# A change to a kernel

A Trainium2 kernel in raw Bass. Each change is traced through the code before it is run; then its result is given, and at the end why.

## The inputs

From the reference program:

~~~python
D_MODEL = 1024
BATCH = 1
SEQ = 256
DEPTH = 2
ATTN_WIDTH = D_MODEL // 2
RNN_WIDTH = D_MODEL - ATTN_WIDTH
DIFF_HEAD_DIM = 64
N_DIFF_HEADS = ATTN_WIDTH // (2 * DIFF_HEAD_DIM)
V_HEAD_DIM = 2 * DIFF_HEAD_DIM
ROT_DIM = DIFF_HEAD_DIM // 4
ROPE_THETA = 500000.0
LRU_BLOCK = 64
N_LRU_BLOCKS = RNN_WIDTH // LRU_BLOCK
CONV_WIDTH = 4
LRU_C = 8.0
D_FF = 4 * D_MODEL
PLE_DIM = 256
Q_BLOCK = 128
EPS = 1e-6
IN_WIDTH = 3 * ATTN_WIDTH + 2 * RNN_WIDTH
DEPTH_2 = 4
N_MIXERS = 3
N_A = (DEPTH_2 + 2) // 3
N_B = (DEPTH_2 + 1) // 3
N_C = DEPTH_2 // 3
N_HEADS = 16
HEAD_DIM = D_MODEL // N_HEADS
D_FF_2 = ((8 * D_MODEL // 3 + 127) // 128) * 128
ROT_DIM_2 = HEAD_DIM // 4
NEG = -1e30
MOBA_BLOCK = 256
MOBA_TOPK = 3
MOBA_Q_CHUNK = 32
MLA_Q_RANK = 384
MLA_KV_RANK = 256
MLA_NOPE = 64
MLA_ROPE = 32
MLA_V = 64
MLA_IN = MLA_Q_RANK + MLA_KV_RANK + MLA_ROPE
_drawn_inputs = setup_inputs
def setup_inputs(seed=0):
    out = dict(first_inputs(seed))
    for name, value in second_inputs(seed + 1).items():
        if name != "x":
            out[name + "_2"] = value
    return out
def setup_inputs(seed=0):
    import zlib
    import numpy as np
    out = dict(_drawn_inputs(seed))
    spreads = {}
    factors = {'lam_q': 3.231,
     'b_gate_a': 8.0,
     'b_gate_x': 8.0,
     'g_ple': 6.744,
     'norm_ffn1_2': 4.065,
     'norm_ffn2_2': 4.866,
     'mla_q_norm_2': 8.0,
     'mla_kv_norm_2': 8.0,
     'final_norm_2': 2.783}
    for name, (base, spread) in spreads.items():
        noise = np.random.default_rng([zlib.crc32(name.encode()), seed]).standard_normal(out[name].shape)
        drawn = base * np.exp(spread * noise) if base else spread * noise
        out[name] = __import__('jax').numpy.asarray(drawn.astype(out[name].dtype))
    for name, factor in factors.items():
        out[name] = (out[name] * factor).astype(out[name].dtype)
    return out
~~~

## The kernel

This version passes the check below. Parts that the changes do not touch are left out, as marked.

~~~python
import math
from contextlib import ExitStack
import numpy as np
import concourse.bass as bass
from concourse import mybir
P = 128
SEQ, D = 256, 1024
TT = SEQ // P
# ... lines 9 to 14 stand in the diff
PAIRS_A = D_FF_A // SEQ
PAIRS_B = D_FF_B // SEQ
HEADS, HD = 16, 64
# ... lines 18 to 21 left out
EPS = 1e-6
# ... lines 23 to 26 left out
CHUNKS_MIX_A, CHUNKS_PLE = 14, 5
CHUNKS_MLP, CHUNKS_FFN = 2 * PAIRS_A, 3 * PAIRS_B
CHUNKS_MIX_B = {"stick": 16, "moba": 16, "mla": 12}
N_CHUNKS = (DEPTH_A * (CHUNKS_MIX_A + CHUNKS_MLP + CHUNKS_PLE)
            + DEPTH_B * 2 * CHUNKS_FFN + sum(CHUNKS_MIX_B[m] for m in MIXERS))
# ... lines 32 to 41 stand in the diff
        self.known, self.take = known, take
        self.sems, self.count, self.marks = {}, {}, {}
# ... lines 44 to 48 left out
    def sig(self, name, key, by=1):
        sem = self.sem(name)
        self.count[name] += by
        assert (name, key) not in self.marks, (name, key)
        self.marks[name, key] = self.count[name]
        return sem, by
    def when(self, name, key):
        return self.sem(name), 1 if self.known is None else self.known[name, key]
# ... lines 57 to 69 left out
def write(nc, known, stream, x, pT, positions, gains, gains_T, lam_qk, lru_cols, gates, consts, out):
# ... lines 71 to 74 left out
    with ctx:
        def sb(name, shape, dt=f32):
            return ctx.enter_context(nc.sbuf_tensor(name, shape, dt))
        S = Signals(known, lambda name: ctx.enter_context(nc.semaphore(name)))
        sig, when = S.sig, S.when
        raw = sb("raw", [P, RAW, CH])
        w_hi = sb("w_hi", [P, SPLIT, CH], f32r)
        w_lo = sb("w_lo", [P, SPLIT, CH], f32r)
        h = sb("h", [P, TT, D])
        xn = sb("xn", [P, TT, D])
        xT = sb("xT", [P, KT, 2, SEQ], f32r)
        cat = sb("cat", [P, KT, 2, SEQ], f32r)
        big = sb("big", [P, 10256])
        gain = sb("gain", [P, D])
        gain_T = sb("gain_T", [P, N_NORMS + 1, KT])
        rb_diag = sb("rb_diag", [P, 2 * SEQ])
        rb, diag = rb_diag[:, 0:SEQ], rb_diag[:, SEQ:2 * SEQ]
        cst = sb("cst", [P, C_END])
        ropeA = sb("ropeA", [P, 2, SEQ])
# ... lines 94 to 96 left out
        acc = ctx.enter_context(nc.psum_tensor("acc", [P, 4, 512], f32))
        tb = ctx.enter_context(nc.psum_tensor("tb", [P, 4, 512], f32))
# ... lines 99 to 101 left out
        def cut(at, *shape):
            n = int(np.prod(shape))
            v = big[:, at:at + n]
            if len(shape) == 2:
                return v.rearrange("p (a b) -> p a b", a=shape[0])
            if len(shape) == 3:
                return v.rearrange("p (a b c) -> p a b c", a=shape[0], b=shape[1])
            return v
# ... lines 110 to 132 left out
        ss, ms, rms, r0, r1, r2, rstd = [small[:, 2 * i:2 * i + 2] for i in range(7)]
        mx, nmx, sm, rs = [small[:, 16 + 32 * i:48 + 32 * i].rearrange("p (m t) -> p m t", t=2) for i in range(4)]
        lam = small[:, 144:146]
        sp8, sp8n = small[:, 146:154], small[:, 154:162]
        t8a, t8b = small[:, 162:170], small[:, 170:178]
        s8 = [small[:, 178 + 8 * i:186 + 8 * i] for i in range(6)]
        cf = small[:, 226:228]
        first_rstd, ss2 = small[:, 238:240], small[:, 240:242]
        row_scale = small[:, 236:238]
        dots = small[:, 228:232]
        dexp = small[:, 232:236]
        def split_hi(act, c, j=0, i=0):
            k = c + j
            if isinstance(i, int) and k + RAW * i >= N_CHUNKS:
                return
            act.wait_ge(raw_full[k % RAW], 16 * (k // RAW + 1) + 16 * i)
            if k >= SPLIT:
                act.wait_ge(chunk_used, k - SPLIT + 1 + RAW * i)
            act.activation(w_hi[:, k % SPLIT, :], raw[:, k % RAW, :], ACT.Copy).then_inc(hi_done, 1)
        def split_lo(dve, c, j=0, i=0):
            k = c + j
            if isinstance(i, int) and k + RAW * i >= N_CHUNKS:
                return
# ... lines 156 to 161 stand in the diff
            pool.tensor_tensor(w_lo[:, k % SPLIT, :], raw[:, k % RAW, :], w_hi[:, k % SPLIT, :],
                               ALU.subtract).then_inc(lo_done, 1)
        def used(eng, k, i=0):
# ... lines 165 to 171 stand in the diff
                order.sort(key=lambda step: step[1])
            for f, kt in order:
                at = kt * width + f * m
                hi, lo = w_hi[:, s, at:at + m], w_lo[:, s, at:at + m]
# ... lines 176 to 184 left out
                yield
        def columns(pe, *args, **kw):
# ... lines 187 to 199 stand in the diff
                    between[step]()
                a_hi = src(kt)[:, 0, t * P:(t + 1) * P]
                a_lo = src(kt)[:, 1, t * P:(t + 1) * P]
                if before_last is not None and (t, nn, kt) == (TT - 1, n - 1, 0):
# ... lines 204 to 210 left out
                if acc_done is not None and kt == kts - 1 and (t, nn) != (1, 1):
                    last.then_inc(*sig("acc_done", (acc_done, t, nn)))
# ... lines 213 to 219 left out
        def h_ready(eng, n, t, half):
            eng.wait_ge(*when("h_new", (n, t, half)))
# ... lines 222 to 231 left out
        def flip_lower(pe, n):
            def before_last():
                h_ready(pe, following(n), 1, 0)
                for t in range(TT):
                    flip(pe, following(n), t, 0)
            return before_last if n + 1 != N_NORMS - 1 else None
        def norm_pe(pe, n, last_kind):
            if last_kind is None:
                for t in range(TT):
                    flip(pe, n, t, 0)
            if last_kind == "ple":
                h_ready(pe, n, 1, 1)
# ... lines 244 to 256 stand in the diff
                h_ready(act, n, t, 1)
                to = xn[:, t, :] if n != BRIDGE + 1 else cut(4096 + D * t, D)
                act.activation(to, h[:, t, :], ACT.Square, accum_out=ss[:, t:t + 1]).then_inc(*sig("sumsq", (n, t)))
            if n == BRIDGE + 1:
                for t in range(TT):
                    act.wait_ge(*when("gained", t))
                    act.activation(cut(4096 + D * (2 + t), D), xn[:, t, :], ACT.Square,
                                   accum_out=ss2[:, t:t + 1]).then_inc(*sig("sumsq", (BRIDGE, t)))
                act.wait_ge(*when("meansq", BRIDGE))
                act.activation(rms, ms, ACT.Sqrt).then_inc(*sig("root", BRIDGE))
            act.wait_ge(*when("meansq", n))
            act.activation(rms, ms, ACT.Sqrt).then_inc(*sig("root", n))
        def spread_act(act, n, kind):
            if kind not in ("mlp", "ple", "end"):
                act.wait_ge(*when("spread", n))
                act.activation(rb, acc[:, 3, 0:SEQ] if kind == "ffn" else tb[:, 3, 0:SEQ], ACT.Copy).then_inc(*sig("rb", n))
        def spread(pe, n, to=tb[:, 3, 0:SEQ]):
            pe.wait_ge(*when("diag", n))
            pe.matmul(to, every, diag, start=True, stop=True).then_inc(*sig("spread", n))
        def newton(dve, root, mean, a, b, out_, key):
            dve.wait_ge(*when("root", key))
            dve.reciprocal(a, root).then_inc(*sig("own", (key, "rc")))
            dve.wait_ge(*when("own", (key, "rc")))
            dve.tensor_tensor(b, a, a, ALU.mult).then_inc(*sig("own", (key, "sq")))
            dve.wait_ge(*when("own", (key, "sq")))
            dve.tensor_tensor(b, b, mean, ALU.mult).then_inc(*sig("own", (key, "xm")))
            dve.wait_ge(*when("own", (key, "xm")))
            dve.tensor_scalar(b, b, -0.5, 1.5, ALU.mult, ALU.add).then_inc(*sig("own", (key, "nt")))
            dve.wait_ge(*when("own", (key, "nt")))
            dve.tensor_tensor(out_, b, a, ALU.mult).then_inc(*sig("own", (key, "rstd")))
            dve.wait_ge(*when("own", (key, "rstd")))
        def x_low(dve, n, b):
            dve.wait_ge(*when("x_hi", (n, b)))
            for kt in (2 * b, 2 * b + 1):
                last = dve.scalar_tensor_tensor(xT[:, kt, 1, :], tb[:, b, (kt % 2) * SEQ:(kt % 2 + 1) * SEQ],
                                                gain_T[:, n, kt:kt + 1], xT[:, kt, 0, :], ALU.mult, ALU.subtract)
            last.then_inc(*sig("x_lo", (n, b)))
        def norm_dve(dve, n, last_kind):
            for b in range(0 if last_kind is None else 1, 4):
                x_low(dve, n, b)
        def factor_dve(dve, n, kind):
            if n == BRIDGE + 1:
                for t in range(TT):
                    dve.wait_ge(*when("sumsq", (n, t)))
                dve.tensor_scalar(ms, ss, 1.0 / D, EPS, ALU.mult, ALU.add).then_inc(*sig("meansq", BRIDGE))
                newton(dve, rms, ms, r0, r1, first_rstd, BRIDGE)
                dve.tensor_tensor(r2, first_rstd, first_rstd, ALU.mult).then_inc(*sig("own", "bridge0"))
                for t in range(TT):
                    dve.wait_ge(*when("sumsq", (BRIDGE, t)))
                dve.wait_ge(*when("own", "bridge0"))
                dve.tensor_tensor(ss2, ss2, r2, ALU.mult).then_inc(*sig("own", "bridge1"))
                dve.wait_ge(*when("own", "bridge1"))
                dve.tensor_scalar(ms, ss2, 1.0 / D, EPS, ALU.mult, ALU.add).then_inc(*sig("meansq", n))
                newton(dve, rms, ms, r0, r1, rstd, n)
                dve.tensor_tensor(rstd, rstd, first_rstd, ALU.mult).then_inc(*sig("own", "bridge2"))
                dve.wait_ge(*when("own", "bridge2"))
            else:
                for t in range(TT):
                    dve.wait_ge(*when("sumsq", (n, t)))
                dve.tensor_scalar(ms, ss, 1.0 / D, EPS, ALU.mult, ALU.add).then_inc(*sig("meansq", n))
                newton(dve, rms, ms, r0, r1, rstd, n)
            if kind == "mlp":
                dve.tensor_tensor(row_scale, rstd, rstd, ALU.mult).then_inc(*sig("own", (n, "scale")))
                dve.wait_ge(*when("own", (n, "scale")))
            if kind == "ffn":
                dve.tensor_scalar(row_scale, rstd, 0.5, None, ALU.mult).then_inc(*sig("own", (n, "scale")))
                dve.wait_ge(*when("own", (n, "scale")))
            if kind == "ple":
# ... lines 325 to 339 stand in the diff
            a = dst.shape[1]
            return dve.tensor_tensor(dst, src, rb.unsqueeze(1).to_broadcast([P, a, SEQ]), ALU.mult)
        def x_ready(pe, n):
# ... lines 343 to 348 stand in the diff
        def residual(dve, n, c_last, scale=None):
            for nn in range(2):
                for t in range(TT):
                    if (t, nn) == (1, 1):
                        if n + 1 != N_NORMS - 1:
                            x_low(dve, n + 1, 0)
                        used(dve, c_last)
                    else:
                        dve.wait_ge(*when("acc_done", (c_last, t, nn)))
                    hv = h[:, t, nn * 512:(nn + 1) * 512]
                    dve.scalar_tensor_tensor(hv, acc[:, 2 * t + nn, :], 1.0 if scale is None else scale[:, t:t + 1], hv,
                                             ALU.mult, ALU.add).then_inc(*sig("h_new", (n + 1, t, nn)))
        def repeat(eng, turns, last_phase, body, at=0):
            apart = 1 if last_phase else 0
            with eng.Fori(at, turns - apart) as i:
# ... lines 364 to 372 stand in the diff
            order = [(f, kt) for f in range(2) for kt in range(KT)]
            if after is not None:
# ... lines 375 to 446 left out
        def ffn_pe(pe, f, c, n):
# ... lines 448 to 452 left out
            def turn(i, first=False):
                for j in range(2):
# ... lines 455 to 461 left out
                    if first and j == 0:
                        pe.wait_ge(*when("rb", n))
                    pe.wait_ge(hid_lo, base + 1 + j + 2 * i)
                    down(pe, c + 4 + 3 * j, j, i, first=first and j == 0)
# ... lines 466 to 472 stand in the diff
                used(act, c + j, i)
                if k:
                    act.wait_ge(hid_p, bg + k + 2 * i)
                act.activation(two(f_bg), up_part(k or None, 0, 1), ACT.Copy).then_inc(hid_b, 1)
# ... lines 477 to 479 left out
            def low_up(k, j, i=0):
# ... lines 481 to 483 left out
                act.activation(two(f_bu), up_part(k, 1, 1), ACT.Copy).then_inc(hid_b, 1)
            def hidden(k, i=0):
                act.wait_ge(hid_t, base + 1 + k + 2 * i)
                act.activation(hid[:, k % 2, :, 0, :], two(f_hid), ACT.Copy).then_inc(hid_hi, 1)
# ... lines 488 to 504 left out
        def ffn_dve(dve, f, c, n):
# ... lines 506 to 539 left out
            def turn(i):
                for j in range(2):
# ... lines 542 to 546 left out
                    split_lo(dve, c, 3 + 3 * j + SPLIT, i)
                    hidden_lo(j + 1, i)
                    if j == 0 or not (isinstance(i, int) and i == LAST_TURN):
# ... lines 550 to 556 stand in the diff
            if kind in ("mlp", "ffn"):
                HT[kind, l], BG[kind, l], BB[kind, l] = at
                at[0] += PAIRS_A if kind == "mlp" else PAIRS_B
                at[1] += 0 if kind == "mlp" else PAIRS_B
                at[2] += PAIRS_A if kind == "mlp" else 2 * PAIRS_B
        def ple_pe(pe, l, c, n):
            for j in range(4):
                pe.wait_ge(*when("x_lo", (n, j)))
                rows(pe, c + j, acc_tn, lambda kt: xT[:, 2 * j + kt, :, :], 2, 2, j == 0, j == 3,
                     view=wide, acc_done=("gate", c) if j == 3 else None,
                     before_last=(lambda: flip(pe, n, 1, 1)) if j == 0 else None)
            pe.wait_ge(*when("p_lo", l))
            rows(pe, c + 4, lambda t, nn: tb[:, 2 * nn + t, :], lambda kt: cat[:, 6 + kt, :, :], 2, 2, True, True, view=wide,
                 acc_done=c + 4, before_last=flip_lower(pe, n))
        def ple_act(act, l, c, n):
            act.wait_ge(*when("p_in", l))
            act.activation(cat[:, 6:8, 0, :], p_in, ACT.Copy).then_inc(*sig("p_hi", l))
# ... lines 574 to 576 left out
            for nn in range(2):
                for t in range(TT):
# ... lines 579 to 582 left out
                    act.activation(xn[:, t, nn * 512:(nn + 1) * 512], acc[:, 2 * t + nn, :], ACT.Sigmoid,
                                   scale=rstd[:, t:t + 1]).then_inc(*sig("gate", (l, t, nn)))
        def ple_dve(dve, l, c, n):
# ... lines 586 to 589 left out
            for nn in range(2):
                for t in range(TT):
# ... lines 592 to 597 left out
                    g, hv = xn[:, t, nn * 512:(nn + 1) * 512], h[:, t, nn * 512:(nn + 1) * 512]
                    dve.tensor_tensor(g, tb[:, 2 * nn + t, :], g, ALU.mult).then_inc(*sig("own", ("ple", l, t, nn)))
                    dve.wait_ge(*when("own", ("ple", l, t, nn)))
                    dve.tensor_tensor(hv, hv, g, ALU.add).then_inc(*sig("h_new", (following(n), t, nn)))
# ... lines 602 to 653 left out
            def add(t, nn):
                hv = h[:, t, nn * 512:(nn + 1) * 512]
                dve.tensor_tensor(hv, acc_tn(t, nn), hv, ALU.add).then_inc(*sig("h_new", (n + 1, t, nn)))
# ... lines 657 to 683 left out
        PLAN = {"moba": plan(True, 24, 6), "stick": plan(False, 22, 6)}
# ... lines 685 to 713 left out
            def product(self, e, u, after=None):
                pe, i = self.pe, self.i
                if u == 0:
                    if e >= 3:
                        fed_taken(pe, self.kind, i, e - 3 if e < 5 else e - 2)
                    if e % 3 == 2:
                        self.at = self.v_by_steps(e)
                    else:
                        o = fed_bank(e)
                        self.at = columns_by_steps(pe, self.c + e, lambda f: o[:, f * SEQ:(f + 1) * SEQ],
                                                   2, KT, SEQ, after=after)
                next(self.at, None)
                if u == UNITS - 1:
                    next(self.at, None)
# ... lines 728 to 775 left out
            dve.tensor_tensor(b, b, cos, ALU.mult).then_inc(*sig("own", ("turn", i, e)))
# ... lines 777 to 889 left out
                    dve.tensor_reduce(mx[:, pair, 1], tb[:, 0:2, P:CAUSAL], AX.X, ALU.max).then_inc(*sig("own", ("mx", i, p)))
# ... lines 891 to 1009 left out
                    dve.tensor_scalar(L, z_banks(p), 0.0, None, ALU.max).then_inc(*sig("own", ("l", i, p)))
# ... lines 1011 to 1015 left out
                    dve.scalar_tensor_tensor(L, L, scale, e, ALU.mult, ALU.add).then_inc(*sig("own", ("m", i, p)))
# ... lines 1017 to 1252 left out
                dve.tensor_tensor(raw_ss, tb[:, k, 0:2], rstd2, ALU.mult).then_inc(*sig("own", ("lat_ss", i, k)))
# ... lines 1254 to 1256 left out
                dve.tensor_tensor(rk, s8[5][:, two_], rstd, ALU.mult).then_inc(*sig("own", ("lat_rk", i, k)))
# ... lines 1258 to 1265 left out
            dve.tensor_tensor(rstd2, rstd, rstd, ALU.mult).then_inc(*sig("own", ("rstd2", i)))
# ... lines 1267 to 1298 left out
        X0, X1, G0, Q0, K0, G1, Q1, K1, V0, V1, Y0, Y1, O0, O1 = range(CHUNKS_MIX_A)
# ... lines 1300 to 1313 left out
        def mix_a_pe(pe, l, c, n):
            def product(j, between={}, after=None):
                o = A_BANK[j]
                for u, _ in enumerate(columns_by_steps(pe, c + j, lambda f: o[:, f * SEQ:(f + 1) * SEQ], 2, KT, SEQ, after=after)):
                    if u in between:
                        between[u]()
# ... lines 1320 to 1361 left out
            def out_rows(j, between={}, **kw):
                at_ = 2 * ((j - Y0 + 2) % 4)
# ... lines 1364 to 1371 stand in the diff
            pe.wait_ge(*when("conv", (l, 3)))
            pe.wait_ge(*when("gates_in", l))
# ... lines 1374 to 1417 left out
        def mix_a_act(act, l, c, n):
# ... lines 1419 to 1422 left out
            def exps(hd):
# ... lines 1424 to 1426 left out
                for u in range(2):
                    m, dst = 2 * hd + u, probs[:, 2 * (hd % 2) + u, :]
                    act.activation(dst[:, 0:P], tb[:, u, 0:P], ACT.Exp, bias=nmx[:, m, 0:1], scale=HD ** -0.5,
                                   accum_out=sm[:, m, 0:1])
                    last = act.activation(dst[:, P:CAUSAL], tb[:, u, P:CAUSAL], ACT.Exp, bias=nmx[:, m, 1:2],
                                          scale=HD ** -0.5, accum_out=sm[:, m, 1:2])
                last.then_inc(*sig("exps", ("a", l, hd)))
            def flip_copy(hd):
# ... lines 1435 to 1437 left out
                act.activation(att_T[:, 0:CAUSAL], tb[:, 2, 0:CAUSAL], ACT.Copy).then_inc(*sig("flip_out", ("a", l, hd)))
            def values(j):
                used(act, c + j)
                g = j - V0
                for t in range(TT):
                    last = act.activation(a_v[:, t, g * SEQ:(g + 1) * SEQ], A_BANK[j][:, t * SEQ:(t + 1) * SEQ], ACT.Copy,
                                          scale=rstd[:, t:t + 1])
                last.then_inc(*sig("v_out", ("a", l, g)))
            def squares(hd):
                act.wait_ge(*when("o_out", (l, hd)))
                for t in range(TT):
                    last = act.activation(a_dump[:, 2 * hd + t, :], a_o[:, t, hd * P:(hd + 1) * P], ACT.Square,
                                          accum_out=s8[2][:, 2 * hd + t:2 * hd + t + 1])
                last.then_inc(*sig("o_sq", (l, hd)))
            def root(g):
                act.wait_ge(*when("o_ms", (l, g)))
                act.activation(s8[1][:, 4 * g:4 * g + 4], s8[0][:, 4 * g:4 * g + 4], ACT.Sqrt)\
                   .then_inc(*sig("root", ("a", l, g)))
            def cat_high(g):
# ... lines 1457 to 1465 stand in the diff
            raw_copy(K0)
            split_hi(act, c, K0 + SPLIT)
# ... lines 1468 to 1471 left out
            act.wait_ge(*when("gates", (l, 1)))
            for t in range(4):
# ... lines 1474 to 1479 stand in the diff
            last.then_inc(*sig("own_act", ("th", l)))
            act.wait_ge(*when("own_act", ("th", l)))
            act.activation(a_r[:, :, :], a_a[:, :, :], ACT.Square).then_inc(*sig("decay", l))
# ... lines 1483 to 1485 left out
            act.activation(a_th[:, :, :], a_th[:, :, :], ACT.Sqrt).then_inc(*sig("lru_root", l))
            raw_copy(Q1)
            act.wait_ge(*when("a_taken", (l, G0)))
# ... lines 1489 to 1518 left out
        def mix_a_dve(dve, l, c, n):
# ... lines 1520 to 1531 left out
            def conv(t):
                dve.wait_ge(*when("a_taken", (l, X0 if t < 2 else X1)))
                for k_ in range(4):
                    src = a_x[:, t, k_:k_ + SEQ]
                    w = par[:, L_CONV + 4 * k_ + t:L_CONV + 4 * k_ + t + 1]
                    if k_ == 0:
                        ins = dve.tensor_scalar(a_xc[:, t, :], src, w, par[:, L_CONVB + t:L_CONVB + t + 1], ALU.mult, ALU.add)
                    else:
                        dve.wait_ge(*when("own", ("cv", l, t, k_ - 1)))
                        ins = dve.scalar_tensor_tensor(a_xc[:, t, :], src, w, a_xc[:, t, :], ALU.mult, ALU.add)
# ... lines 1542 to 1546 left out
                dve.tensor_reduce(mx[:, pair, 1], tb[:, 0:2, P:CAUSAL], AX.X, ALU.max).then_inc(*sig("own", ("mx", "a", l, hd)))
                dve.wait_ge(*when("own", ("mx", "a", l, hd)))
                dve.tensor_scalar(nmx[:, pair, :], mx[:, pair, :], -(HD ** -0.5), None, ALU.mult).then_inc(*sig("top", ("a", l, hd)))
            def weights(hd):
# ... lines 1551 to 1558 left out
                dve.scalar_tensor_tensor(p1[:, P:CAUSAL], p1[:, P:CAUSAL], cf[:, 1:2], p0[:, P:CAUSAL], ALU.mult,
                                         ALU.add).then_inc(*sig("weights", ("a", l, hd)))
# ... lines 1561 to 1566 left out
            def sub_norm(g):
# ... lines 1568 to 1570 left out
                dve.tensor_scalar(s8[0][:, four], s8[2][:, four], 1.0 / P, EPS, ALU.mult, ALU.add).then_inc(*sig("o_ms", (l, g)))
                newton(dve, s8[1][:, four], s8[0][:, four], s8[3][:, four], s8[4][:, four], s8[5][:, four], ("a", l, g))
                for hd in (2 * g, 2 * g + 1):
                    for t in range(TT):
                        o = a_o[:, t, hd * P:(hd + 1) * P]
                        last = dve.tensor_scalar(o, o, s8[5][:, 2 * hd + t:2 * hd + t + 1], None, ALU.mult)
                last.then_inc(*sig("o_normed", (l, g)))
            def cat_low(g):
# ... lines 1579 to 1585 stand in the diff
            conv(1)
# ... lines 1587 to 1592 stand in the diff
            take(G0)
            split_lo(dve, c, G0 + SPLIT)
# ... lines 1595 to 1599 left out
            dve.tensor_tensor(a_i[:, :, :], a_i[:, :, :], a_xc[:, :, :], ALU.mult).then_inc(*sig("own", ("ix", l)))
# ... lines 1601 to 1603 left out
            dve.scalar_tensor_tensor(a_th[:, :, :], a_r[:, :, :], 1.0, a_th[:, :, :], ALU.add, ALU.mult).then_inc(*sig("lru_m", l))
# ... lines 1605 to 1609 left out
            dve.tensor_tensor(a_i[:, :, :], a_i[:, :, :], a_th[:, :, :], ALU.mult).then_inc(*sig("own", ("b", l)))
# ... lines 1611 to 1623 left out
            for g in range(2):
                part = slice(2 * g, 2 * g + 2)
                dve.tensor_tensor(a_gr[:, part, :], a_gr[:, part, :], a_xc[:, part, :], ALU.mult).then_inc(*sig("lru_y", (l, g)))
            weights(2)
            for g in range(2):
                part = slice(2 * g, 2 * g + 2)
# ... lines 1630 to 1646 left out
        def start_act(act):
            act.wait_ge(*when("dots", 0))
            act.activation(dexp, dots, ACT.Exp).then_inc(*sig("dexp", 0))
            act.wait_ge(*when("lam_abs", 0))
            act.activation(t8b, t8a, ACT.Exp, scale=-1.0).then_inc(*sig("own_act", "st0"))
            act.wait_ge(*when("own_act", "st0"))
            act.activation(t8b, t8b, ACT.Ln, bias=1.0).then_inc(*sig("lam_ln", 0))
# ... lines 1654 to 1666 stand in the diff
            own(dve.tensor_tensor(prod, cut(0, 256), cut(256, 256), ALU.mult))
# ... lines 1668 to 1673 stand in the diff
                g = lru_par[:, l, L_SUB:L_END]
                own(dve.tensor_tensor(lam[:, l:l + 1], dexp[:, 2 * l + 1:2 * l + 2], dexp[:, 2 * l:2 * l + 1], ALU.subtract))
                own(dve.tensor_scalar(lam[:, l:l + 1], lam[:, l:l + 1], -init, None, ALU.add))
                own(dve.tensor_scalar(g, g, 1.0 - init, None, ALU.mult))
            own(dve.tensor_scalar(sp8.rearrange("p (l t) -> p l t", l=2), lru_par[:, :, L_LAM:L_SUB], -1.0, 0.0, ALU.mult, ALU.max))
# ... lines 1679 to 1685 stand in the diff
            magic = 1.5 * 2.0 ** 23
            own(dve.tensor_scalar(turns, ang, 1.0 / (2 * math.pi), magic, ALU.mult, ALU.add))
            own(dve.tensor_scalar(turns, turns, magic, None, ALU.subtract))
# ... lines 1689 to 1691 left out
            for part in (p1, p2, p3):
                own(dve.scalar_tensor_tensor(ang, turns, -part, ang, ALU.mult, ALU.add))
# ... lines 1694 to 1700 stand in the diff
               "mla": (mla_pe, mla_act, mla_dve)}
        raw_full = [S.sem(f"raw_full{s}") for s in range(RAW)]
        hi_done, lo_done, chunk_used = S.sem("hi_done"), S.sem("lo_done"), S.sem("chunk_used")
# ... lines 1704 to 1707 left out
        def _(sp):
            xv = x.rearrange("(t p) d -> p t d", p=P)
            for t in range(TT):
# ... lines 1711 to 1733 stand in the diff
                    pool.dma_start(a_bd, gates[l, :, :]).then_inc(*sig("gates_in", l, 16))
                if n == BRIDGE + 1:
                    pool.wait_ge(*when("gain_in", BRIDGE))
                    for t in range(TT):
                        pool.wait_ge(*when("h_new", (n, t, 1)))
                        pool.tensor_tensor(xn[:, t, :], h[:, t, :], gain[:, :], ALU.mult).then_inc(*sig("gained", t))
                if kind == "mlp":
                    pool_lo(pool, c + CHUNKS_MLP - 2 + SPLIT)
                if kind == "ffn" and l != 2 * DEPTH_B - 1:
                    pool_lo(pool, c + CHUNKS_FFN - 2 + SPLIT)
# ... lines 1744 to 1749 stand in the diff
                        pool.tensor_copy(m_k[HD:P, 8 * g:8 * g + 8, :],
                                         kr_buf[HD:P, :].unsqueeze(1).to_broadcast([P - HD, 8, SEQ]))\
# ... lines 1752 to 1757 stand in the diff
            pe.wait_ge(*when("ident_in", 0))
            for kind, l, c, n in PHASES[:-1]:
                norm_pe(pe, n, last_kind)
                MIX[kind][0](pe, l, c, n)
# ... lines 1762 to 1787 stand in the diff
            dve.wait_ge(*when("x_in0", 0))
            for t in range(TT):
                dve.wait_ge(*when(f"x_in{t}", 0))
                for half_ in range(2):
# ... lines 1792 to 1818 stand in the diff
                    MIX[kind][2](dve, l, c, n)
                last_kind = kind
# ... lines 1821 to 1860 left out
    kt = w.shape[0] // P
# ... lines 1862 to 1889 left out
        kind = MIXERS[i]
# ... lines 1891 to 1914 left out
    gains = []
# ... lines 1916 to 1959 left out
~~~

## The check

Each version is built for the chip and then run in the instruction-level simulator with its race detector on. The run must end, and the outputs must be finite and agree with the reference within bounds. A version can fail by a data race, a semaphore race, a deadlock, NaN or inf, wrong values, a read of memory that it has not written, or a refusal by the build. The simulator fills memory that was never written with NaN and refuses most reads of bytes that still belong to an earlier tile. The race detector takes semaphore waits and drains, with what follows from them, as order. Queue order serves between TensorE's matmuls and transposes, except in the row-tile case below; on another engine it does not order a compute instruction's write after an earlier compute instruction's read, whatever the distance. It also counts as data races, when nothing orders them, two engines on one PSUM bank and 32-partition quadrant, reads included; two matmuls from different row tiles of one tiling mode into one bank and quadrant; and two Pool instructions in which different Q7 cores both read or both write the same 16 partitions, the cores being counted from each operand's start partition. A wait on an engine's compute instruction covers its earlier compute instructions. Most reads of SBUF or PSUM bytes last written under another tensor's name are refused, padding included.

## Change 1, to the kernel above

~~~diff
--- before.py
+++ after.py
@@ -9,6 +9,7 @@
 KT = D // P
 CH = 2048
 RAW, SPLIT = 6, 3
+HALF = CH // 2
 DEPTH_A, DEPTH_B = 2, 4
 D_FF_A = 4 * D
 D_FF_B = ((8 * D // 3 + 127) // 128) * 128
@@ -32,10 +33,9 @@
 assert N_CHUNKS % RAW == 0
 BRIDGE = 3 * DEPTH_A
 N_NORMS = 3 * DEPTH_A + 1 + 3 * DEPTH_B + 1
-C_ID, C_ROT, C_FOLD, C_TRI, C_ALL, C_STRICT, C_CAUSNEG, C_STRNEG = [i * P for i in range(8)]
-C_COSM, C_SINM, C_TURN = [8 * P + i * SEQ for i in range(3)]
-C_FREQ = 8 * P + 3 * SEQ
-C_END = C_FREQ + 1
+C_ID, C_FREQ = 0, P
+C_ROT, C_FOLD, C_TRI, C_ALL, C_STRICT, C_CAUSNEG, C_STRNEG = [P + 1 + i * P for i in range(7)]
+C_COSM, C_SINM, C_TURN, C_END = [8 * P + 1 + i * SEQ for i in range(4)]
 L_CONV, L_CONVB, L_BA, L_BX, L_LAM, L_SUB, L_END = 0, 16, 20, 24, 28, 32, 33
 class Signals:
     def __init__(self, known, take):
@@ -156,6 +156,15 @@
             dve.wait_ge(hi_done, k + 1 + RAW * i)
             dve.tensor_tensor(w_lo[:, k % SPLIT, :], raw[:, k % RAW, :], w_hi[:, k % SPLIT, :],
                               ALU.subtract).then_inc(lo_done, 1)
+        def half_hi(act, j):
+            act.wait_ge(*(when("half_in", 0) if j == 0 else (raw_full[0], 16)))
+            p = slice(j * HALF, (j + 1) * HALF)
+            act.activation(w_hi[:, 0, p], raw[:, 0, p], ACT.Copy).then_inc(*(sig("half_hi", 0) if j == 0 else (hi_done, 1)))
+        def half_lo(dve, j):
+            dve.wait_ge(*(when("half_hi", 0) if j == 0 else (hi_done, 1)))
+            p = slice(j * HALF, (j + 1) * HALF)
+            dve.tensor_tensor(w_lo[:, 0, p], raw[:, 0, p], w_hi[:, 0, p],
+                              ALU.subtract).then_inc(*(sig("half_lo", 0) if j == 0 else (lo_done, 1)))
         def pool_lo(pool, k):
             pool.wait_ge(hi_done, k + 1)
             pool.wait_ge(lo_done, k)
@@ -165,7 +174,10 @@
             eng.wait_ge(chunk_used, k + 1 + RAW * i)
         def columns_by_steps(pe, c, dst, tiles, kts, width, i=0, src=None, m=P, after=None):
             src = xT if src is None else src
-            pe.wait_ge(lo_done, c + 1 + RAW * i)
+            if c == 0:
+                pe.wait_ge(*when("half_lo", 0))
+            else:
+                pe.wait_ge(lo_done, c + 1 + RAW * i)
             s = c % SPLIT
             order = [(f, kt) for f in range(tiles) for kt in range(kts)]
             if after is not None:
@@ -187,13 +199,13 @@
             for _ in columns_by_steps(pe, *args, **kw):
                 pass
         def rows(pe, c, dst, src, kts, n, start, stop, i=0, view=None, acc_done=None, after=None, before_last=None,
-                 between=None):
+                 between=None, by_tile=False):
             pe.wait_ge(lo_done, c + 1 + RAW * i)
             s = c % SPLIT
             order = [(t, nn, kt) for t in range(TT) for nn in range(n) for kt in range(kts)]
             if after is not None:
                 order.sort(key=lambda step: step[2])
-            elif acc_done is not None:
+            elif acc_done is not None and not by_tile:
                 order.sort(key=lambda step: step[1])
             for step, (t, nn, kt) in enumerate(order):
                 if between is not None and step in between:
@@ -244,13 +256,15 @@
             flip(pe, n, 0, 1)
             if n == 0:
                 flip(pe, n, 1, 1)
+        def x_high(act, n, b):
+            act.wait_ge(*when("transposed", (n, b)))
+            for kt in (2 * b, 2 * b + 1):
+                last = act.activation(xT[:, kt, 0, :], tb[:, b, (kt % 2) * SEQ:(kt % 2 + 1) * SEQ], ACT.Copy,
+                                      scale=gain_T[:, n, kt:kt + 1])
+            last.then_inc(*sig("x_hi", (n, b)))
         def norm_act(act, n):
             for b in range(4):
-                act.wait_ge(*when("transposed", (n, b)))
-                for kt in (2 * b, 2 * b + 1):
-                    last = act.activation(xT[:, kt, 0, :], tb[:, b, (kt % 2) * SEQ:(kt % 2 + 1) * SEQ], ACT.Copy,
-                                          scale=gain_T[:, n, kt:kt + 1])
-                last.then_inc(*sig("x_hi", (n, b)))
+                x_high(act, n, b)
         def factor_act(act, n):
             for t in range(TT):
                 h_ready(act, n, t, 0)
@@ -325,15 +339,10 @@
                 dve.nop().then_inc(*sig("rstd", n))
             elif kind == "mlp":
                 pass
-            elif kind != "end":
+            else:
                 for t in range(TT):
                     last = dve.tensor_scalar(diag[:, t * P:(t + 1) * P], ident, rstd[:, t:t + 1], -0.125, ALU.mult, ALU.mult)
                 last.then_inc(*sig("diag", n))
-            else:
-                dve.wait_ge(*when("gain_in", n))
-                for t in range(TT):
-                    dve.scalar_tensor_tensor(xn[:, t, :], h[:, t, :], rstd[:, t:t + 1], gain[:, :],
-                                             ALU.mult, ALU.mult).then_inc(*sig("normed", (n, t)))
         def by_rb(dve, dst, src, n, first):
             if first:
                 dve.wait_ge(*when("rb", n))
@@ -343,6 +352,8 @@
             def after(kt):
                 if kt == 2 and n:
                     flip(pe, n, 1, 1)
+                if kt == KT // 2 and n == 0:
+                    pe.wait_ge(lo_done, 1)
                 if kt % 2 == 0:
                     pe.wait_ge(*when("x_lo", (n, kt // 2)))
             return after
@@ -364,9 +375,9 @@
                 body(i)
             for i in range(turns - apart, turns):
                 body(i)
-        def down(pe, c, k_slot, i=0, first=False, last=False, before_last=None):
+        def down(pe, c, k_slot, i=0, first=False, last=False, before_last=None, by_tile=False):
             rows(pe, c, acc_tn, lambda kt: hid[:, k_slot, kt, :, :], 2, 2, first, last, i, wide,
-                 acc_done=c if last else None, before_last=before_last)
+                 acc_done=c if last else None, before_last=before_last, by_tile=by_tile)
         def up(pe, c, banks, i=0, after=None):
             pe.wait_ge(lo_done, c + 1 + RAW * i)
             s = c % SPLIT
@@ -466,7 +477,8 @@
             turn(0, True)
             repeat(pe, (PAIRS_B - 1) // 2, f == 2 * DEPTH_B - 1, turn, 1)
             pe.wait_ge(hid_lo, base + PAIRS_B)
-            down(pe, c + CHUNKS_FFN - 1, (PAIRS_B - 1) % 2, last=True, before_last=flip_lower(pe, n))
+            down(pe, c + CHUNKS_FFN - 1, (PAIRS_B - 1) % 2, last=True, before_last=flip_lower(pe, n),
+                 by_tile=f == 2 * DEPTH_B - 1)
         def ffn_act(act, f, c, n):
             base, bg = HT[("ffn", f)], BG[("ffn", f)]
             def low_gate(k, j, i=0):
@@ -550,7 +562,67 @@
                         split_lo(dve, c, 4 + 3 * j + SPLIT, i)
             LAST_TURN = (PAIRS_B - 1) // 2 - 1
             repeat(dve, LAST_TURN + 1, True, turn)
-            residual(dve, n, c + CHUNKS_FFN - 1, row_scale)
+            if f < 2 * DEPTH_B - 1:
+                residual(dve, n, c + CHUNKS_FFN - 1, row_scale)
+            else:
+                end_dve(dve, n, c + CHUNKS_FFN - 1)
+        END = N_NORMS - 1
+        e_ss, e_ms, e_rms, e_r0, e_r1, e_rstd = [s8[i] for i in range(6)]
+        def end_dve(dve, n, c_last):
+            def add(t, nn):
+                if (t, nn) == (1, 1):
+                    used(dve, c_last)
+                else:
+                    dve.wait_ge(*when("acc_done", (c_last, t, nn)))
+                hv = h[:, t, nn * 512:(nn + 1) * 512]
+                dve.scalar_tensor_tensor(hv, acc[:, 2 * t + nn, :], row_scale[:, t:t + 1], hv,
+                                         ALU.mult, ALU.add).then_inc(*sig("h_new", (END, t, nn)))
+            def mean(t):
+                dve.wait_ge(*when("sumsq", (END, t)))
+                dve.tensor_tensor(e_ss[:, 4 + t:5 + t], e_ss[:, 2 * t:2 * t + 1], e_ss[:, 2 * t + 1:2 * t + 2],
+                                  ALU.add).then_inc(*sig("own", ("end", t)))
+                dve.wait_ge(*when("own", ("end", t)))
+                dve.tensor_scalar(e_ms[:, t:t + 1], e_ss[:, 4 + t:5 + t], 1.0 / D, EPS, ALU.mult,
+                                  ALU.add).then_inc(*sig("meansq", (END, t)))
+            def factor(t):
+                one = slice(t, t + 1)
+                newton(dve, e_rms[:, one], e_ms[:, one], e_r0[:, one], e_r1[:, one], e_rstd[:, one], (END, t))
+                dve.nop().then_inc(*sig("end_rstd", t))
+            add(0, 0)
+            add(0, 1)
+            add(1, 0)
+            mean(0)
+            add(1, 1)
+            factor(0)
+            mean(1)
+            factor(1)
+            dve.wait_ge(*when("end_gained", (1, 0)))
+            dve.tensor_scalar(xn[:, 1, 0:512], xn[:, 1, 0:512], e_rstd[:, 1:2], None, ALU.mult).then_inc(*sig("end_half", 0))
+        def end_act(act):
+            for t in range(TT):
+                for nn in range(2):
+                    h_ready(act, END, t, nn)
+                    part = slice(nn * 512, (nn + 1) * 512)
+                    last = act.activation(cut(D * t + 512 * nn, 512), h[:, t, part], ACT.Square,
+                                          accum_out=e_ss[:, 2 * t + nn:2 * t + nn + 1])
+                last.then_inc(*sig("sumsq", (END, t)))
+                if t == 0:
+                    act.preload_act_table_set("sqrt_and_others")
+                act.wait_ge(*when("meansq", (END, t)))
+                act.activation(e_rms[:, t:t + 1], e_ms[:, t:t + 1], ACT.Sqrt).then_inc(*sig("root", (END, t)))
+            for t in range(TT):
+                act.wait_ge(*when("end_rstd", t))
+                act.wait_ge(*when("end_gained", (t, 1)))
+                part = slice(0, D) if t == 0 else slice(512, D)
+                act.activation(xn[:, t, part], xn[:, t, part], ACT.Copy, scale=e_rstd[:, t:t + 1])\
+                   .then_inc(*sig("normed", (t, 1)))
+        def end_pool(pool):
+            pool.wait_ge(*when("gain_in", END))
+            for t in range(TT):
+                for nn in range(2):
+                    part = slice(nn * 512, (nn + 1) * 512)
+                    h_ready(pool, END, t, nn)
+                    pool.tensor_tensor(xn[:, t, part], h[:, t, part], gain[:, part], ALU.mult).then_inc(*sig("end_gained", (t, nn)))
         HT, BG, BB = {}, {}, {}
         at = [0, 0, 0]
         for kind, l, c, n in PHASES:
@@ -1364,8 +1436,8 @@
                 rows(pe, c + j, acc_tn, lambda kt: cat[:, at_ + kt, :, :], 2, 2, j == Y0, j == O1, view=wide,
                      between=between, **kw)
             product(X0, after=x_ready(pe, n))
-            product(X1, {7: lambda: spread(pe, n)})
-            product(G0)
+            product(X1)
+            product(G0, {8 if l == 0 else 2: lambda: spread(pe, n)})
             pe.wait_ge(*when("rb", n))
             product(Q0)
             product(K0, {7: lambda: rotate(Q0)})
@@ -1457,9 +1529,12 @@
                 act.wait_ge(*when("o_T", (l, g)))
                 act.activation(cat[:, 2 * g:2 * g + 2, 0, :], two(tb[:, g, :]), ACT.Copy, scale=par[:, L_SUB:L_END])\
                    .then_inc(*sig("cat_hi", ("a", l, g)))
-            split_hi(act, c, X0 + SPLIT)
+            if l:
+                split_hi(act, c, X0 + SPLIT)
             spread_act(act, n, "mix_a")
             split_hi(act, c, X1 + SPLIT)
+            if l == 0:
+                start_act(act)
             split_hi(act, c, G0 + SPLIT)
             raw_copy(Q0)
             split_hi(act, c, Q0 + SPLIT)
@@ -1474,6 +1549,7 @@
                 last = act.activation(a_i[:, t, :], i_bank(t), ACT.Sigmoid, bias=par[:, L_BX + t:L_BX + t + 1])
             last.then_inc(*sig("gate_sig", l))
             act.wait_ge(*when("own_act", ("r", l, 3)))
+            act.wait_ge(*when("factors", 0))
             for t in range(4):
                 act.activation(a_a[:, t, :], a_r[:, t, :], ACT.Exp, scale=sp8n[:, 4 * l + t:4 * l + t + 1])
                 last = act.activation(a_th[:, t, :], a_r[:, t, :], ACT.Tanh, scale=sp8[:, 4 * l + t:4 * l + t + 1])
@@ -1579,7 +1655,8 @@
                 dve.wait_ge(*when("cat_hi", ("a", l, g)))
                 dve.scalar_tensor_tensor(cat[:, 2 * g:2 * g + 2, 1, :], two(tb[:, g, :]), par[:, L_SUB:L_END],
                                          cat[:, 2 * g:2 * g + 2, 0, :], ALU.mult, ALU.subtract).then_inc(*sig("cat_lo", ("a", l, g)))
-            split_lo(dve, c, X0 + SPLIT)
+            if l:
+                split_lo(dve, c, X0 + SPLIT)
             take(X0)
             take(X1)
             conv(0)
@@ -1587,6 +1664,9 @@
             split_lo(dve, c, X1 + SPLIT)
             conv(2)
             conv(3)
+            if l == 0:
+                start_factors(dve)
+                dve.wait_ge(*when("sines", 0))
             dve.tensor_tensor(rb_cos, rb, ropeA[:, 0, :], ALU.mult)
             dve.tensor_tensor(rb_sin, rb, ropeA[:, 1, :], ALU.mult).then_inc(*sig("own", ("tables", l)))
             dve.wait_ge(*when("own", ("tables", l)))
@@ -1654,13 +1734,16 @@
             act.wait_ge(*when("angle", 0))
             act.activation(ropeA[:, 1, :], cut(1024, SEQ), ACT.Sin)
             act.activation(ropeA[:, 0, :], cut(1536, SEQ), ACT.Sin).then_inc(*sig("sines", 0))
-        def start_dve(dve):
+        def in_turn(dve, part):
             steps = [0]
             def own(ins):
                 steps[0] += 1
-                ins.then_inc(*sig("own", ("start", steps[0])))
-                dve.wait_ge(*when("own", ("start", steps[0])))
-            dve.wait_ge(*when("start_in", 2))
+                ins.then_inc(*sig("own", (part, steps[0])))
+                dve.wait_ge(*when("own", (part, steps[0])))
+            return own
+        def start_dots(dve):
+            own = in_turn(dve, "dots")
+            dve.wait_ge(*when("start_in", 1))
             dve.wait_ge(*when("gain_T_in", 0))
             own(dve.tensor_tensor(gain_T[:, BRIDGE + 1, :], gain_T[:, BRIDGE + 1, :], gain_T[:, BRIDGE, :], ALU.mult))
             prod = cut(512, 256)
@@ -1668,6 +1751,8 @@
             dve.tensor_reduce(dots, prod.rearrange("p (a d) -> p a d", a=4), AX.X, ALU.add).then_inc(*sig("dots", 0))
             dve.scalar_tensor_tensor(t8a.rearrange("p (l t) -> p l t", l=2), lru_par[:, :, L_LAM:L_SUB], -1.0,
                                      lru_par[:, :, L_LAM:L_SUB], ALU.mult, ALU.max).then_inc(*sig("lam_abs", 0))
+        def start_factors(dve):
+            own = in_turn(dve, "factors")
             dve.wait_ge(*when("dexp", 0))
             for l in range(DEPTH_A):
                 init = 0.8 - 0.6 * math.exp(-0.3 * l)
@@ -1679,7 +1764,11 @@
             dve.wait_ge(*when("lam_ln", 0))
             own(dve.tensor_tensor(sp8, sp8, t8b, ALU.add))
             own(dve.tensor_scalar(sp8, sp8, 8.0, None, ALU.mult))
-            own(dve.tensor_scalar(sp8n, sp8, -1.0, None, ALU.mult))
+            dve.tensor_scalar(sp8n, sp8, -1.0, None, ALU.mult).then_inc(*sig("factors", 0))
+        def start_angles(dve):
+            own = in_turn(dve, "angles")
+            dve.wait_ge(*when("places_in", 0))
+            dve.wait_ge(*when("ident_in", 0))
             ang, turns, angc, tmp = cut(1024, SEQ), cut(1280, SEQ), cut(1536, SEQ), cut(1792, SEQ)
             own(dve.tensor_copy(ang, ropeA[:, 1, :].bitcast(mybir.dt.int32)))
             own(dve.tensor_scalar(ang, ang, cst[:, C_FREQ:C_FREQ + 1], None, ALU.mult))
@@ -1694,7 +1783,6 @@
             own(dve.tensor_scalar(ang, ang, 3.1415925, -3.1415925, ALU.min, ALU.max))
             own(dve.scalar_tensor_tensor(tmp, ang, -1.0, ang, ALU.mult, ALU.max))
             dve.tensor_scalar(angc, tmp, -1.0, math.pi / 2, ALU.mult, ALU.add).then_inc(*sig("angle", 0))
-            dve.wait_ge(*when("sines", 0))
         MIX = {"mix_a": (mix_a_pe, mix_a_act, mix_a_dve), "mlp": (mlp_pe, mlp_act, mlp_dve),
                "ple": (ple_pe, ple_act, ple_dve), "ffn": (ffn_pe, ffn_act, ffn_dve),
                "stick": (stick_pe, stick_act, stick_dve), "moba": (moba_pe, moba_act, moba_dve),
@@ -1711,23 +1799,29 @@
                 sp.dma_start(h[:, t, :], xv[:, t, :]).then_inc(*sig(f"x_in{t}", 0, 16))
             def load(k, row):
                 sp.dma_start(raw[:, k, :], stream[row, :, :]).then_inc(raw_full[k], 16)
-            for k in range(RAW):
+            sp.dma_start(raw[:, 0, 0:HALF], stream[0, :, 0:HALF]).then_inc(*sig("half_in", 0, 16))
+            sp.dma_start(raw[:, 0, HALF:CH], stream[0, :, HALF:CH]).then_inc(raw_full[0], 16)
+            load(1, 1)
+            sp.dma_start(cst[:, C_ROT:C_END], consts[:, C_ROT:C_END]).then_inc(*sig("const_in", 0, 16))
+            for k in range(2, RAW):
                 load(k, k)
             with sp.Fori(0, N_CHUNKS // RAW - 1) as i:
                 for k in range(RAW):
                     sp.wait_ge(lo_done, k + 1 + RAW * i)
                     load(k, i * RAW + (RAW + k))
             for t in range(TT):
-                sp.wait_ge(*when("normed", (N_NORMS - 1, t)))
+                sp.wait_ge(*when("normed", (t, 1)))
+                if t:
+                    sp.wait_ge(*when("end_half", 0))
                 sp.dma_start(out[t * P:(t + 1) * P, :], xn[:, t, :]).then_inc(*sig("stored", t, 16))
             sp.wait_ge(*when("stored", TT - 1))
         @block.gpsimd
         def _(pool):
             pool.memset(a_x[:, :, 0:3], 0.0).then_inc(*sig("zeroed", "x"))
+            pool.dma_start(ropeA[:, 1, :].bitcast(mybir.dt.int32), positions.partition_broadcast(P)).then_inc(*sig("places_in", 0, 16))
+            pool.wait_ge(raw_full[1], 16)
             pool.dma_start(lru_par[:, :, :], lru_cols).then_inc(*sig("start_in", 0, 16))
-            pool.dma_start(ropeA[:, 1, :].bitcast(mybir.dt.int32), positions.partition_broadcast(P)).then_inc(*sig("start_in", 1, 16))
-            pool.dma_start(cut(0, 512), lam_qk.partition_broadcast(P)).then_inc(*sig("start_in", 2, 16))
-            pool.dma_start(gain[:, :], gains[0, :].partition_broadcast(P)).then_inc(*sig("gain_in", BRIDGE, 16))
+            pool.dma_start(cut(0, 512), lam_qk.partition_broadcast(P)).then_inc(*sig("start_in", 1, 16))
             for kind, l, c, n in PHASES:
                 if kind == "mix_a":
                     pool.wait_ge(*when("sumsq", (n, 1)))
@@ -1744,6 +1838,8 @@
                 if kind == "ple":
                     pool.wait_ge(*when("h_new", (n - 1, 1, 1)))
                     pool.dma_start(p_in, pT[l, :, :, :]).then_inc(*sig("p_in", l, 16))
+                    if l == DEPTH_A - 1:
+                        pool.dma_start(gain[:, :], gains[0, :].partition_broadcast(P)).then_inc(*sig("gain_in", BRIDGE, 16))
                 if kind == "mla":
                     pool.wait_ge(*when("kr_done", l))
                     for g in range(2):
@@ -1752,6 +1848,8 @@
                             .then_inc(*sig("k_rope", (l, g)))
                     pool.wait_ge(*when("h_new", (n + 1, 1, 1)))
                     pool.dma_start(gain[:, :], gains[1, :].partition_broadcast(P)).then_inc(*sig("gain_in", N_NORMS - 1, 16))
+                if kind == "end":
+                    end_pool(pool)
         @block.tensor
         def _(pe):
             last_kind = None
@@ -1762,26 +1860,32 @@
                 last_kind = kind
         @block.scalar
         def _(act):
-            act.dma_start(cst[:, 0:P], consts[:, 0:P]).then_inc(*sig("ident_in", 0, 16))
+            act.dma_start(cst[:, 0:C_ROT], consts[:, 0:C_ROT]).then_inc(*sig("ident_in", 0, 16))
             act.dma_start(gain_T[:, :, :], gains_T).then_inc(*sig("gain_T_in", 0, 16))
-            act.dma_start(cst[:, P:C_END], consts[:, P:C_END]).then_inc(*sig("const_in", 0, 16))
+            act.preload_act_table_set("sqrt_and_others")
             act.wait_ge(*when("gain_T_in", 0))
             last_kind = None
             for kind, l, c, n in PHASES:
+                if n == 0:
+                    x_high(act, n, 0)
+                    half_hi(act, 0)
+                    x_high(act, n, 1)
+                    x_high(act, n, 2)
+                    half_hi(act, 1)
+                    x_high(act, n, 3)
+                    for k in range(1, SPLIT + 1):
+                        split_hi(act, k)
+                elif kind != "end":
+                    norm_act(act, n)
+                    split_hi(act, c, -1 + SPLIT)
                 if kind != "end":
-                    norm_act(act, n)
-                if n == 0:
-                    for k in range(SPLIT):
-                        split_hi(act, k)
-                else:
-                    split_hi(act, c, -1 + SPLIT)
-                factor_act(act, n)
-                if n == 0:
-                    start_act(act)
+                    factor_act(act, n)
                 if kind not in ("ffn", "mla", "mix_a"):
                     spread_act(act, n, kind)
                 if kind != "end":
                     MIX[kind][1](act, l, c, n)
+                else:
+                    end_act(act)
                 last_kind = kind
         @block.vector
         def _(dve):
@@ -1792,27 +1896,35 @@
                     dve.nop().then_inc(*sig("h_new", (0, t, half_)))
             last_kind = None
             for kind, l, c, n in PHASES:
-                if kind != "end":
-                    norm_dve(dve, n, last_kind)
                 if n == 0:
-                    for k in range(SPLIT):
-                        split_lo(dve, k)
+                    x_low(dve, n, 0)
+                    half_lo(dve, 0)
+                    x_low(dve, n, 1)
+                    x_low(dve, n, 2)
+                    half_lo(dve, 1)
+                    x_low(dve, n, 3)
+                    split_lo(dve, 1)
+                    start_angles(dve)
+                    split_lo(dve, 2)
+                    split_lo(dve, 3)
                     dve.wait_ge(*when("const_in", 0))
                     dve.tensor_copy(bfc[:, 0, :], ident)
                     dve.tensor_copy(bfc[:, 1, :], cst[:, C_CAUSNEG:C_CAUSNEG + P])
                     dve.tensor_copy(bfc[:, 2, :], cst[:, C_STRNEG:C_STRNEG + P]).then_inc(*sig("masks", 0))
-                else:
+                elif kind != "end":
+                    norm_dve(dve, n, last_kind)
                     if last_kind not in ("ffn", "mlp"):
                         split_lo(dve, c, -2 + SPLIT)
-                    elif kind != "end":
+                    else:
                         dve.wait_ge(lo_done, c - 1 + SPLIT)
                     if kind != "mlp":
                         split_lo(dve, c, -1 + SPLIT)
-                factor_dve(dve, n, kind)
+                if kind != "end":
+                    factor_dve(dve, n, kind)
                 if kind == "mlp":
                     split_lo(dve, c, -1 + SPLIT)
                 if n == 0:
-                    start_dve(dve)
+                    start_dots(dve)
                 if kind == "mix_a":
                     dve.wait_ge(*when("zeroed", "x"))
                 if kind != "end":
~~~

### Trace

1. Hunks in order.
 - Constants: `HALF`=1024; `C_FREQ` moves beside `C_ID`.
 - `half_hi`/`half_lo`: halves of slot 0 of `raw`, `w_hi`, `w_lo`; semaphores `half_in`, `half_hi`, `half_lo`, `hi_done`, `lo_done`, `raw_full[0]`.
 - `columns_by_steps`: chunk 0 waits `half_lo`. `rows`/`down`: `by_tile`.
 - `x_high` split out; the "end" arm of `factor_dve` removed; `after` waits `lo_done` 1.
 - `end_dve`, `end_act`, `end_pool`: `s8`, `xn`, `big` 0..2047, `h`.
 - `mix_a`: spread moved into G0; `start_act`, `start_factors` moved in; wait on `factors`.
 - `start_dve` split in three. DMAs of constants, positions, `lam_qk`, `gain` moved. Engine main loops reordered.

2. Constants. `C_ROT`=129, steps of 128 give `C_STRNEG`=897, ending at 1025 = `C_COSM`; 1025+768 = 1793 = `C_END`, the old total. `ident_in` covers columns 0..128, so `C_FREQ` is included; `const_in` covers 129..1792. The two DMAs are disjoint and fill the tensor. The host lines that fill `consts` are left out; they are unchanged, and whether they index by `C_*` cannot be read.

3. Does every reader of constants have a wait? `start_angles` waits `ident_in` before `C_FREQ`. The mask copies wait `const_in`. PE reads `every` in `spread` after `diag`, which VectorE signals after its `const_in` wait. Later PE users follow that point.

4. Chunk 0 by halves. `half_in` reaches 16 from the first DMA, `raw_full[0]` 16 from the second, so later waits `16 * (k // RAW + 1)` keep their values. `half_hi(1)` makes `hi_done` 1, `half_lo(1)` makes `lo_done` 1; `split_hi(1)` makes 2. `at = kt * 256 + f * 128`: kt 0..3 end at column 1024, exactly `HALF`. X0 passes `after`, so its order is sorted by kt, and at kt 4 PE waits `lo_done` 1. The line that calls `after` is left out; it already had to precede the kt's matmuls for `x_lo`.

5. Reload of `raw[:, 0]`: SP waits `lo_done` 1. That is VectorE's second half, which covers its first half, and it waited `hi_done` 1, which covers both ScalarE reads. Closed on both readers.

6. Can `split_hi(3)` stall? It needs `chunk_used` 1, the end of X0. X0 needs four `x_lo` and both halves, all queued before it on ScalarE and VectorE. VectorE's `split_lo(3)` waits `hi_done` 4 after that. X1 needs `lo_done` 2, G0 `lo_done` 3; neither count depends on chunk 3. In `mix_a`, `if l:` drops the second split of chunk 3, so counts continue at 4.

7. Spread inside G0. `spread` writes `tb[:, 3, 0:SEQ]` with `start=True` at step 8 of 16 (step 2 in layer 1). Is G0's own bank tb 3? `A_BANK` is left out. In the passing code G0 followed the spread with no `rb` wait, the wait being before Q0; had G0 shared that bank, ScalarE's copy of it would have collided. So G0 lies elsewhere. Step 8 exists, since the `yield` stands inside a 16-turn loop.

8. Cycle check for `start_act`. ScalarE reaches it after `spread_act` and `split_hi(4)`; these need `diag` and X1 only. It waits `dots`, `lam_abs`, `angle`, all issued before VectorE's `take(X0)`. VectorE reaches `start_factors` after `conv(3)` and `split_lo(4)`, whose `hi_done` 5 comes from before `start_act`. It then gets `dexp`, `lam_ln`, `sines`. ScalarE later waits `factors` before `sp8n`. No ring.

9. Live scratch during layer 0. Angles in `big` 1024..2047 now outlive the start of `mix_a`, until `sines`. Who may write them before that? `take` writes `a_x`, `conv` writes `a_xc`. The old code zeroed `a_x` columns before start scratch was written without losing them, and these zeros recur every 259 words or so, which keeps `a_x` off 1024..2047. `a_bd` was also filled by a DMA held only by `sumsq` while the start work ran, so it was off that range too. `a_xc` is carved in left-out lines, so its place cannot be checked.

10. ScalarE's `raw_copy(Q0)` now has only an `rb` older than the Sin reads behind it through PE. If its destination overlapped 1024..2047, that write would be unordered after the reads. The destination is left out; no printed line places it there.

11. Start DMAs. `start_dots` waits `start_in` key 1 = 32, the full count of both DMAs, so `lru_par` and `lam_qk` have landed before `conv` reads its columns. Pool's `raw_full[1]` 16 can be met only by the first load, as the next waits `lo_done` 2. `places_in` has its own semaphore. `gain` for the bridge loads in the last `ple`, earlier than `gain_in` is waited; no reader before it remains.

12. End, VectorE. With `by_tile` the groups finish (0,0), (0,1), (1,0), then the chunk; the adds wait in that order, each on its own acc bank. `before_last` is None for this norm, so no flip is lost. `mean(0)` sums `e_ss` columns 0 and 1 into 4; `mean(1)` sums columns 2 and 3 into 5. `newton` works per column with `own` waits, so `dve.nop()` signals after the last write completed. The Trainium skill warns that a trailing nop alone is no completion signal, but here `when("own", (key, "rstd"))` stands before it.

13. End, Pool and ScalarE. Pool reads SBUF only, legal; `gain_in` and `h_new` precede. ScalarE scales xn tile 0 after `end_gained` (0,1), covering (0,0); in tile 1 VectorE takes 0..511 and ScalarE 512..1023. SP waits `normed` and, for tile 1, `end_half`. All writers are covered. The removed `normed` from VectorE has no other waiter shown.

14. ScalarE's squares go to `cut(0..2047)`, starting when PE may still read `hid` for tile 1. Is `hid` in that part of `big`? Its definition is left out. Had it been, this would be a data race. VectorE's earlier reads are covered by `h_new`.

15. The end phase drops `split_hi`/`split_lo`: their index c+2 with c = `N_CHUNKS` returned at once. `preload_act_table_set` changes no data as used; its legality is not shown by any line.

16. Printed lines close every semaphore count and order examined. The riskiest new access is the end square into `big` beside PE's `hid` reads, with the angle scratch second; only left-out placements could make them faults. For the other new overlap, xn in the tail, `act.wait_ge(*when("end_gained", (t, 1)))` closes ScalarE's side and `dve.wait_ge(*when("end_gained", (1, 0)))` closes VectorE's. A pass is expected; a data race is the likeliest alternative.

Verdict before the run: it passes the check (chance of passing: 70 in 100).

### Result

The version passed the check.

## Why change 1 passed

A near version failed with a semaphore race:

~~~text
SemaphoreRace: DVE (I-16322) increments semaphore 121:normed from 1 to 2 and is not ordered after SP (I-130)'s wait for it >= 1, which can be met by Activation (I-13042) (incremented it to 1) and also by this update: on hardware the wait may pass after either.
~~~

From that version to this one:

~~~diff
--- before.py
+++ after.py
@@ -598,5 +598,5 @@
             factor(1)
             dve.wait_ge(*when("end_gained", (1, 0)))
-            dve.tensor_scalar(xn[:, 1, 0:512], xn[:, 1, 0:512], e_rstd[:, 1:2], None, ALU.mult).then_inc(*sig("normed", (1, 0)))
+            dve.tensor_scalar(xn[:, 1, 0:512], xn[:, 1, 0:512], e_rstd[:, 1:2], None, ALU.mult).then_inc(*sig("end_half", 0))
         def end_act(act):
             for t in range(TT):
@@ -1813,5 +1813,5 @@
                 sp.wait_ge(*when("normed", (t, 1)))
                 if t:
-                    sp.wait_ge(*when("normed", (t, 0)))
+                    sp.wait_ge(*when("end_half", 0))
                 sp.dma_start(out[t * P:(t + 1) * P, :], xn[:, t, :]).then_inc(*sig("stored", t, 16))
             sp.wait_ge(*when("stored", TT - 1))
~~~

Tile 1's `xn` is finished by two engines, VectorE on columns 0..511 and ScalarE on 512..1023, while SP stores tile 0 once ScalarE's `normed` (0, 1) arrives. It could most easily have broken in how those completions are counted.

The near version had VectorE signal `sig("normed", (1, 0))`. VectorE's last multiply needs `e_rstd` for tile 1 and `end_gained` (1, 0), neither of which depends on SP's first wait or on ScalarE's scaling of tile 0. VectorE could therefore raise `normed` first, and SP's `wait_ge(*when("normed", (t, 1)))` for t = 0 could pass with tile 0 unscaled. The message names this: DVE's increment from 1 to 2 is not ordered after SP's wait for >= 1, which Activation's or this update can meet.

Here VectorE signals `sig("end_half", 0)`, and SP, under `if t:`, waits with `sp.wait_ge(*when("end_half", 0))` in place of the near version's wait on `normed` (t, 0). Only ScalarE raises `normed`, in its issue order, so a value of 1 means tile 0. Only VectorE raises `end_half`, once. The rule behind the message: a wait must not be satisfiable by another engine's increment that is ordered neither after the wait nor after the increments that the wait counted.

On a chip. No chip run of this version is shown, and a pass in the simulator leaves that open.

The trace in hindsight. The forecast was right. Step 13 decided it in part: it paired SP's two waits with both writers of tile 1, but asked only whether bytes were covered, not which engines increment `normed`, the point the near run turns on. Step 8's "these need `diag` and X1 only" is not true of the printed code: for l = 0 the spread is issued at step 8 of G0, so `spread_act` also needs G0's first steps, and with them `lo_done` 3. That count comes from splits queued before `start_act`, so the finding of no ring stands. Steps 7, 9, 10 and 14 rest on left-out placements: `A_BANK`, the `big` views, `raw_copy`'s destination, `hid`. Step 9's "keeps `a_x` off 1024..2047" is inference, since the view of `a_x` is not printed. The pass settles that the checker met no conflict at the squares into `big`, the late angle scratch or the moved spread, that the constants' host layout agrees, and that the build accepts `preload_act_table_set`.

To carry over. When a tile's completion is split between two engines, list which engine raises each semaphore and check that no wait on a shared counter can be met by the other engine's unordered increment; separate counters keep each value's meaning.
